# A change to a kernel

A Trainium2 kernel in raw Bass. Each change is traced through the code before it is run; then its result is given, and at the end why.

## The inputs

From the reference program:

~~~python
D_MODEL = 1024
BATCH = 1
SEQ = 256
DEPTH = 2
CHUNK = 64
Q_BLOCK = 128
ROPE_THETA = 10000.0
NORM_EPS = 1e-6
N_EVEN = (DEPTH + 1) // 2
N_ODD = DEPTH // 2
A_HEADS = D_MODEL // 128
A_HEAD_DIM = 64
A_LEFT_CHUNKS = 8
A_BAND = (A_LEFT_CHUNKS + 1) * CHUNK
A_MAX_REL = 256
A_WIDTH = A_HEADS * A_HEAD_DIM
B_HEADS = D_MODEL // 128
B_NOPE_DIM = 64
B_ROPE_DIM = 32
B_V_DIM = 64
B_Q_LORA = D_MODEL // 4
B_KV_LORA = D_MODEL // 8
B_WIDTH = B_HEADS * B_V_DIM
EVEN_IN = 3 * A_WIDTH + B_Q_LORA + B_KV_LORA + B_ROPE_DIM
EVEN_MIX = A_WIDTH + B_WIDTH
C_HEAD_DIM = 64
C_HEADS = D_MODEL // (2 * C_HEAD_DIM)
C_WIDTH = C_HEADS * 2 * C_HEAD_DIM
FF_DENSE = 2816
N_EXPERTS = 8
TOP_K = 2
FF_EXPERT = 3584
kernel_name = "hybrid_chunk_causal_relpos_mla_diffattn_moe"
_drawn_inputs = setup_inputs
def setup_inputs(seed: int = 0) -> dict:
    key = jax.random.key(seed)
    ks = iter(jax.random.split(key, 32))
    f32 = jnp.float32
    def w(shape, fan_in):
        return jax.random.normal(next(ks), shape, f32) * (fan_in ** -0.5)
    def gain(shape):
        return 1.0 + 0.02 * jax.random.normal(next(ks), shape, f32)
    x = jax.random.normal(next(ks), (BATCH, SEQ, D_MODEL), f32)
    offset = jax.random.randint(next(ks), (BATCH, 1), 0, 16, dtype=jnp.int32) * CHUNK
    positions = (offset + jnp.arange(SEQ, dtype=jnp.int32)[None, :]).astype(jnp.int32)
    return {
        "x": x,
        "positions": positions,
        "mix_norm_g": gain((DEPTH, D_MODEL)),
        "ffn_norm_g": gain((DEPTH, D_MODEL)),
        "w_in_even": w((N_EVEN, D_MODEL, EVEN_IN), D_MODEL),
        "rel_bias_a": 0.5 * jax.random.normal(next(ks), (N_EVEN, A_HEADS, 2 * A_MAX_REL + 1), f32),
        "q_norm_b": gain((N_EVEN, B_Q_LORA)),
        "w_uq_b": w((N_EVEN, B_Q_LORA, B_HEADS * (B_NOPE_DIM + B_ROPE_DIM)), B_Q_LORA),
        "kv_norm_b": gain((N_EVEN, B_KV_LORA)),
        "w_ukv_b": w((N_EVEN, B_KV_LORA, B_HEADS * (B_NOPE_DIM + B_V_DIM)), B_KV_LORA),
        "w_out_even": w((N_EVEN, EVEN_MIX, D_MODEL), EVEN_MIX),
        "w_in_odd": w((N_ODD, D_MODEL, 3 * C_WIDTH), D_MODEL),
        "lambda_q1": 0.1 * jax.random.normal(next(ks), (N_ODD, C_HEAD_DIM), f32),
        "lambda_k1": 0.1 * jax.random.normal(next(ks), (N_ODD, C_HEAD_DIM), f32),
        "lambda_q2": 0.1 * jax.random.normal(next(ks), (N_ODD, C_HEAD_DIM), f32),
        "lambda_k2": 0.1 * jax.random.normal(next(ks), (N_ODD, C_HEAD_DIM), f32),
        "subln_g": gain((N_ODD, 2 * C_HEAD_DIM)),
        "w_out_odd": w((N_ODD, C_WIDTH, D_MODEL), C_WIDTH),
        "w_gu_dense": w((N_EVEN, D_MODEL, 2 * FF_DENSE), D_MODEL),
        "w_down_dense": w((N_EVEN, FF_DENSE, D_MODEL), FF_DENSE),
        "w_router": w((N_ODD, D_MODEL, N_EXPERTS), D_MODEL),
        "w_gu_moe": w((N_ODD, N_EXPERTS, D_MODEL, 2 * FF_EXPERT), D_MODEL),
        "w_down_moe": w((N_ODD, N_EXPERTS, FF_EXPERT, D_MODEL), FF_EXPERT),
        "final_norm_g": gain((D_MODEL,)),
    }
def setup_inputs(seed=0):
    import zlib
    import numpy as np
    out = dict(_drawn_inputs(seed))
    spreads = {}
    factors = {'q_norm_b': 6.061, 'lambda_q2': 8.0, 'subln_g': 2.889, 'final_norm_g': 2.889}
    for name, (base, spread) in spreads.items():
        noise = np.random.default_rng([zlib.crc32(name.encode()), seed]).standard_normal(out[name].shape)
        drawn = base * np.exp(spread * noise) if base else spread * noise
        out[name] = __import__('jax').numpy.asarray(drawn.astype(out[name].dtype))
    for name, factor in factors.items():
        out[name] = (out[name] * factor).astype(out[name].dtype)
    return out
~~~

## The kernel

This version passes the check below. Parts that the changes do not touch are left out, as marked.

~~~python
import concourse.bass as bass
from concourse import mybir
from contextlib import ExitStack
import numpy as np
P = 128
D = 1024
S = 256
TT = S // P
KB = D // P
EVEN_IN = 1952
A_HEADS, A_DH, A_REL = 8, 64, 513
B_HEADS, B_NOPE, B_ROPE, B_V = 8, 64, 32, 64
B_QK = B_NOPE + B_ROPE
B_QL, B_KVL = 256, 128
C_HEADS, C_DH, C_DV = 8, 64, 128
FF_DENSE = 2816
# ... lines 17 to 20 left out
B_SCALE = B_QK ** -0.5
C_SCALE = C_DH ** -0.5
LAMBDA_INIT = 0.8 - 0.6 * float(np.exp(-0.3))
CH = 512
MAX_PASS = N_EXP + 3
C_ID, C_TRI, C_ONES, C_IOTA = 0, 128, 256, 384
# ... lines 27 to 29 left out
RAW, SPLIT = 6, 3
T_IN0, T_UQ, T_UKV, T_IN0V, T_OUT0 = 0, 6, 7, 8, 10
T_FFN = 14
N_FULL = FF_DENSE // CH
T_IN1 = T_FFN + 6 * N_FULL + 3
T_OUT1 = T_IN1 + 12
# ... lines 36 to 43 left out
def build(nc, a):
    F, R, I32 = mybir.dt.float32, mybir.dt.float32r, mybir.dt.int32
# ... lines 46 to 58 left out
    with ctx:
        def sb(name, shape, dt=F, where=ctx):
            return where.enter_context(nc.sbuf_tensor(name, shape, dt))
        def sem(name):
            return ctx.enter_context(nc.semaphore(name))
# ... lines 64 to 74 left out
        xn = sb("xn", [P, TT, D])
# ... lines 76 to 80 left out
        minus_half = sb("minus_half", [P, 32])
        ssq = sb("ssq", [P, 32])
        ms = sb("ms", [P, 32])
        rstd = sb("rstd", [P, 32])
# ... lines 85 to 88 left out
        rden = sb("rden", [P, 24, 4])
# ... lines 90 to 92 left out
        ident = consts[:, C_ID:C_ID + P]
# ... lines 94 to 100 left out
        g_sub = small_g[:, B_QL + B_KVL:]
        with ExitStack() as reuse:
            xhi = sb("xhi", [P, KB, S], R, reuse)
            xlo = sb("xlo", [P, KB, S], R, reuse)
# ... lines 105 to 108 left out
        with ExitStack() as reuse:
            proj = sb("proj", [P, TT, EVEN_IN], F, reuse)
# ... lines 111 to 116 left out
            with ExitStack() as again:
                lat = sb("lat", [P, TT, B_QL + B_KVL], F, again)
# ... lines 119 to 123 left out
            probs = [sb(f"probs{i}", [P, 384], F, reuse) for i in range(2)]
# ... lines 125 to 130 left out
        with ExitStack() as reuse:
# ... lines 132 to 139 left out
            diff = [sb(f"diff{i}", [P, 384], F, reuse) for i in range(2)]
            diffT = [sb(f"diffT{i}", [P, 384], F, reuse) for i in range(2)]
# ... lines 142 to 168 left out
        ps = ctx.enter_context(nc.psum_tensor("ps", [P, 8, CH], F))
        s_x = sem("x_loaded")
        s_consts, s_small, s_bias_in, s_lam_in, s_wr_in, s_pos = [sem(n) for n in (
            "consts_loaded", "small_gains_loaded", "bias_loaded", "lambda_loaded", "router_loaded", "positions_loaded")]
        s_gain = [sem(f"gain_loaded{i}") for i in range(2)]
        s_rows, s_gfull, s_gT, s_fr = [sem(n) for n in ("gain_rows_loaded", "gains_transposed", "gains_ready", "constants_rounded")]
        s_raw = [sem(f"raw_loaded{i}") for i in range(RAW)]
        s_hi, s_lo, s_used = sem("hi_ready"), sem("lo_ready"), sem("tile_used")
        full = [sem(f"bank_full{i}") for i in range(8)]
        free = [sem(f"bank_free{i}") for i in range(8)]
        s_sq, s_ms, s_rstd, s_xn = [sem(n) for n in ("squares_summed", "mean_ready", "rstd_ready", "normed")]
        s_hiT, s_loT = sem("left_hi_ready"), sem("left_lo_ready")
        s_dve, s_pool, s_const = sem("vector_step"), sem("pool_step"), sem("exponent_set")
        s_lat, s_rope, s_bias = [sem(n) for n in ("latents_normed", "rotated_b", "bias_masked")]
        s_trig, s_sin, s_lam = sem("angles_ready"), sem("sines_ready"), sem("lambda_terms")
        s_sc, s_nm, s_exp, s_diff = [sem(n) for n in ("scores_full", "maxima_ready", "exponentials_ready", "difference_ready")]
# ... lines 185 to 190 stand in the diff
        s_logT, s_logS = sem("logitsT_full"), sem("logitsT_ready")
        s_wr, s_log, s_dlt, s_ex, s_cho, s_rank, s_order = [sem(n) for n in (
            "router_split", "logits_full", "second_minus_first", "second_exp", "choice_ready", "ranks_full", "passes_ready")]
        s_tok, s_tlo = sem("tokens_hi"), sem("tokens_split")
        m_sel, m_aux, m_auxr, m_x, m_xhi, m_xlo, m_act, m_h, m_t, m_thi, m_tr, m_yhi, m_ylo, m_acc, m_add = [
            sem(n) for n in (
# ... lines 197 to 199 left out
        last_acc, last_add = sem("last_scatter_full"), sem("last_scatter_added")
        s_fin, s_out = sem("final_normed"), sem("stored")
        use, uses, fulls = {}, [0] * 8, [0] * 8
        def plan(key, bank, counted=True):
# ... lines 204 to 206 left out
        def plan_left(stage):
            for g in range(4):
                plan(("left", stage, g), 4 + g % 2, counted=False)
# ... lines 210 to 215 left out
        UNITS0, UNITS = A_HEADS + B_HEADS, A_HEADS + B_HEADS + C_HEADS
# ... lines 217 to 227 left out
        plan_heads("kA", 2)
        plan_columns("in0", 2, 1)
# ... lines 230 to 236 stand in the diff
        before_ffn = list(uses)
        plan_left(3)
        for c in range(6):
            plan_columns("in1", c, c % 2)
            if c == 2:
                plan_heads("qC", 4)
# ... lines 243 to 249 stand in the diff
        before_moe = list(uses)
        def wait_full(eng, key):
            eng.wait_ge(full[use[key][0]], use[key][1] + 1)
        def wait_free(eng, key):
            eng.wait_ge(free[use[key][0]], use[key][2] + 1)
        def bank(key):
            return ps[:, use[key][0], :]
        def spread(ap, shape, axis):
            return ap.unsqueeze(axis).to_broadcast(shape)
        def raw_count(n):
            return 16 * (n // RAW + 1)
        def width_of(n):
            return {0: 1664, 1: 1664, T_UQ: 1536, T_UKV: 1024}.get(n, 2048)
# ... lines 263 to 272 stand in the diff
        @block.sync
        def _(sp):
            for t in range(TT):
                sp.dma_start(h[:, t, :], a["x"][0, t * P:(t + 1) * P, :]).then_inc(s_x, 16)
            def load(n, dst_shape, src):
# ... lines 278 to 280 left out
                dst = raw[n % RAW][:, 0:k * m].rearrange("p (k m) -> p k m", k=k)
                sp.dma_start(dst, src).then_inc(s_raw[n % RAW], 16)
            for i, c in enumerate(IN0_ORDER[:3]):
                width = min(CH, EVEN_IN - c * CH)
# ... lines 285 to 296 left out
            with sp.Fori(1, N_FULL) as j:
                for r in range(6):
                    n = T_FFN + 4 + r
                    sp.wait_ge(s_lo, (j - 1) * 6 + (n - RAW + 1))
                    dst = raw[n % RAW][:, :].rearrange("p (k m) -> p k m", k=4)
                    if r < 4:
                        half, b = r // 2, r % 2
                        src = w_gu[:, 4 * b:4 * b + 4, ds(j * CH + half * FF_DENSE, CH)]
                    else:
                        src = w_dn[:, ds(j * 4 - 4, 4), (r - 4) * CH:(r - 3) * CH]
# ... lines 307 to 309 left out
            for half in range(2):
                at = half * FF_DENSE + N_FULL * CH
# ... lines 312 to 321 left out
            def expert_tiles(first, e):
                def put(i, src):
                    sp.wait_ge(s_lo, first + (i - RAW + 1))
                    n_slot = (T_MOE + i) % RAW
                    dst = raw[n_slot][:, :].rearrange("p (k m) -> p k m", k=4)
# ... lines 327 to 333 left out
                with sp.Fori(1, M_CH) as j:
                    for r in range(6):
                        sp.wait_ge(s_lo, (j - 1) * 6 + first + (4 + r - RAW + 1))
                        n_slot = (T_MOE + 4 + r) % RAW
                        dst = raw[n_slot][:, :].rearrange("p (k m) -> p k m", k=4)
                        src = gu(r // 2, r % 2, j * CH) if r < 4 else dn(j * 4 - 4, r - 4)
# ... lines 340 to 353 left out
        def _(act):
# ... lines 355 to 360 left out
            act.dma_start(small_g[:, B_QL:B_QL + B_KVL],
                          a["kv_norm_b"][0:1, :].to_broadcast([P, B_KVL])).then_inc(s_small, 16)
            act.dma_start(g_sub, a["subln_g"][0:1, :].to_broadcast([P, C_DV])).then_inc(s_small, 16)
# ... lines 364 to 366 left out
            def split(n):
# ... lines 368 to 371 left out
                nc.scalar.activation(whi[n % SPLIT][:, 0:w], raw[n % RAW][:, 0:w], ACT.Copy).then_inc(s_hi, 1)
            def upto(n):
                while done[0] <= n:
                    split(done[0])
                    done[0] += 1
            def squares(k):
# ... lines 378 to 385 stand in the diff
                            col = G_COL[GAIN[stage]] + 2 * g + i
                            last = nc.scalar.activation(xhi[:, 2 * g + i, :], bank(("left", stage, g))[:, i * S:(i + 1) * S],
                                                        ACT.Copy, scale=gT[:, col:col + 1])
                        last.then_inc(s_hiT, 1)
                        continue
                    nc.scalar.activation(xhi[:, 2 * g:2 * g + 2, :], bank(("left", stage, g)).rearrange(
                        "p (k s) -> p k s", k=2), ACT.Copy).then_inc(s_hiT, 1)
            def copy_out(key, dst, src=None, scale=1.0):
                nc.scalar.activation(dst, bank(key) if src is None else src, ACT.Copy,
                                     scale=scale).then_inc(free[use[key][0]], 1)
            def scale_of(k, t):
                return rstd[:, 2 * k + t:2 * k + t + 1]
            def heads_hi(name, dst, groups):
                for g in range(groups):
                    wait_full(act, (name, g))
                    nc.scalar.activation(dst[:, 2 * g:2 * g + 2, :].rearrange("p k s -> p (k s)"), bank((name, g)),
                                         ACT.Copy).then_inc(s_qkhi, 1)
            act.wait_ge(s_consts, 16)
# ... lines 404 to 428 stand in the diff
                copy_out(("in0", 0, t), proj[:, t, 0:CH], scale=scale_of(MIX0, t))
            wait_full(act, "lat0")
            nc.scalar.activation(lhi[:, 0:2, :], bank("lat0").rearrange("p (k s) -> p k s", k=2), ACT.Copy).then_inc(s_hiT, 1)
            wait_full(act, "lat1")
            nc.scalar.activation(lhi[:, 2, :], bank("lat1")[:, 0:S], ACT.Copy).then_inc(s_hiT, 1)
# ... lines 434 to 437 left out
            act.wait_ge(s_used, T_IN0 + 6)
# ... lines 439 to 448 left out
            for c in range(2):
                for t in range(TT):
                    src = bank(("ukv", c, t)).rearrange("p (a b) -> p a b", a=4)
# ... lines 452 to 464 left out
            def exponentials(u):
# ... lines 466 to 468 left out
                if u >= UNITS0 + 2:
                    act.wait_ge(s_diff, u - UNITS0 - 1)
                for m in range(1 if u < UNITS0 else 2):
                    for t, (c0, c1) in enumerate(((0, 128), (128, 384))):
                        col = 2 * m + t
                        src = biased[u % 2][:, c0:c1] if u < A_HEADS else ps[:, 2 * (u % 2) + m, c0:c1]
                        dst = probs[u % 2][:, c0:c1] if u < UNITS0 else probs1[u % 2][:, m, c0:c1]
                        last = nc.scalar.activation(
                            dst, src, ACT.Exp, bias=nmx[:, u, col:col + 1],
                            scale=1.0 if u < A_HEADS else B_SCALE if u < UNITS0 else C_SCALE,
                            accum_out=den[:, u, col:col + 1])
                last.then_inc(s_exp, 1)
            def probs_out(u, dst):
                act.wait_ge(s_ptf, u + 1)
# ... lines 483 to 494 stand in the diff
            upto(T_FFN + 3)
            def silu(j, width):
                for t in range(TT):
                    last = nc.scalar.activation(act_g[:, t, 0:width], ps[:, t, 0:width], ACT.Silu, scale=scale_of(FFN0, t))
                last.then_inc(f_act, 1)
            def hid_hi(j, k=4):
                act.wait_ge(f_t, j + 1)
                nc.scalar.activation(hidhi[:, 0:k, :], ps[:, 4:6, :].rearrange("p b (k s) -> p (b k) s", k=2)[:, 0:k, :],
                                     ACT.Copy).then_inc(f_hhi, 1)
            act.wait_ge(s_used, T_FFN + 2)
            act.wait_ge(s_rstd, RSTD[FFN0])
# ... lines 506 to 535 left out
            nc.scalar.activation(wrhi[:], wr[:], ACT.Copy).then_inc(s_wr, 1)
# ... lines 537 to 539 left out
            act.wait_ge(s_used, T_IN1 + 10)
            act.wait_ge(s_rstd, RSTD[MIX1])
# ... lines 542 to 544 left out
            upto(T_IN1 + 13)
            act.wait_ge(s_used, T_IN1 + 12)
            for t in range(TT):
# ... lines 548 to 568 stand in the diff
            left_hi(5)
            squares(FFN1)
            upto(T_MOE + 2)
            for t in range(TT):
                act.wait_ge(s_xn, t + 1)
                nc.scalar.activation(thi[:, t, :], xn[:, t, :], ACT.Copy).then_inc(s_tok, 1)
            act.wait_ge(s_dlt, 1)
            nc.scalar.activation(rs[:, 5, :], rs[:, 4, :], ACT.Exp).then_inc(s_ex, 1)
            def gathered_hi(p):
                act.wait_ge(m_x, p + 1)
                nc.scalar.activation(xghi[:], ps[:, 6:8, :].rearrange("p b (k s) -> p (b k) s", k=4),
                                     ACT.Copy).then_inc(m_xhi, 1)
            def output_hi(p):
                act.wait_ge(m_auxr, p + 1)
                act.wait_ge(s_used, p * M_TILES + (T_MOE + M_TILES))
                nc.scalar.activation(yhi[:], ps[:, 3:5, :].rearrange("p b n -> p (b n)"), ACT.Copy,
                                     scale=gslot[:, 0:1]).then_inc(m_yhi, 1)
# ... lines 586 to 627 left out
        def _(pool):
            steps = [0]
            def step(i):
                i.then_inc(s_pool, 1)
# ... lines 632 to 648 stand in the diff
                step(pool.tensor_copy(cc[:, :, cols], trig[:, 2, :, 16:48]))
                step(pool.tensor_scalar(ss[:, :, cols], trig[:, 3, :, 16:48], 2.0 * half - 1.0, None, ALU.mult))
            settle()
# ... lines 652 to 661 left out
            for t in range(TT):
                for half in range(2):
                    at = B_NOPE + 16 * half
                    pool.tensor_copy(kB[:, t, :, at:at + 16],
                                     spread(ropeB[:, 2 * half, t, :], [P, B_HEADS, 16], 1)).then_inc(s_rope, 1)
# ... lines 667 to 669 left out
            for t in range(TT):
# ... lines 671 to 675 left out
                pool.tensor_tensor(x1, ropeQ[:, 0, :, :], ropeQ[:, 1, :, :], ALU.subtract).then_inc(s_rope, 1)
                pool.tensor_tensor(x2, ropeQ[:, 2, :, :], ropeQ[:, 3, :, :], ALU.add).then_inc(s_rope, 1)
                pool.wait_ge(s_rope, 4 + 2 * (t + 1))
            rsqrt(3, 2 * FFN0, 2)
            rsqrt(4, 2 * MIX1, 2)
            pool.wait_ge(s_rstd, 4)
            for table in (cc, ss):
# ... lines 683 to 691 stand in the diff
            def step(i):
                i.then_inc(s_dve, 1)
                steps[0] += 1
            def settle():
                dve.wait_ge(s_dve, steps[0])
            def upto(n):
                while done[0] <= n:
                    m = done[0]
                    dve.wait_ge(s_hi, m + 1)
                    w = width_of(m)
                    dve.tensor_tensor(wlo[m % SPLIT][:, 0:w], raw[m % RAW][:, 0:w], whi[m % SPLIT][:, 0:w].bitcast(F),
# ... lines 703 to 709 stand in the diff
                mean(2 * k, 2, D).then_inc(s_ms, 1)
            def norm(k, gains, done_sem):
                dve.wait_ge(s_rstd, RSTD[k])
                dve.wait_ge(s_gain[gains], 16)
# ... lines 714 to 721 stand in the diff
                        for i in range(2):
                            col = G_COL[GAIN[stage]] + 2 * g + i
                            last = dve.scalar_tensor_tensor(xlo[:, 2 * g + i, :], bank(key)[:, i * S:(i + 1) * S], gT[:, col:col + 1],
                                                            xhi[:, 2 * g + i, :].bitcast(F), ALU.mult, ALU.subtract)
                        last.then_inc(s_loT, 1)
                        continue
                    dve.tensor_tensor(xlo[:, 2 * g:2 * g + 2, :], bank(key).rearrange("p (k s) -> p k s", k=2),
                                      xhi[:, 2 * g:2 * g + 2, :].bitcast(F), ALU.subtract).then_inc(s_loT, 1)
            def heads_lo(name, dst, groups, first):
                for g in range(groups):
                    dve.wait_ge(s_qkhi, first + g + 1)
                    dve.tensor_tensor(dst[1][:, 2 * g:2 * g + 2, :].rearrange("p k s -> p (k s)"), bank((name, g)),
                                      dst[0][:, 2 * g:2 * g + 2, :].rearrange("p k s -> p (k s)").bitcast(F),
                                      ALU.subtract).then_inc(free[use[(name, g)][0]], 1)
            def add_columns(stage, c):
                for t in range(TT):
                    part = h[:, t, c * CH:(c + 1) * CH]
# ... lines 739 to 745 stand in the diff
            dve.wait_ge(s_consts, 16)
            dve.wait_ge(s_pos, 16)
            step(dve.tensor_copy(pos_f[:], pos_i[:]))
            settle()
# ... lines 750 to 770 left out
            for t in range(TT):
                for i, (c0, c1) in enumerate(((0, B_QL), (B_QL, B_QL + B_KVL))):
                    col = LAT + 2 * t + i
# ... lines 774 to 783 left out
            for i in range(2):
                last = dve.tensor_tensor_reduce(out=lam_in[:, 2 * i, :], in0=lam_in[:, 2 * i, :], in1=lam_in[:, 2 * i + 1, :],
                                                scale=1.0, scalar=0.0, op0=ALU.mult, op1=ALU.add, accum_out=lam[:, i:i + 1])
# ... lines 787 to 798 left out
            def maxima(u):
                dve.wait_ge(s_sc, u + 1)
                if u < A_HEADS:
                    if u >= 2:
                        dve.wait_ge(s_exp, u - 1)
# ... lines 804 to 809 left out
                for m in range(maps):
                    for t, (c0, c1) in enumerate(((0, 128), (128, 384))):
                        col = 2 * m + t
                        src = biased[u % 2][:, c0:c1] if u < A_HEADS else ps[:, 2 * (u % 2) + m, c0:c1]
                        step(dve.reduce_max(mx[:, u, col:col + 1], src, AX.X))
# ... lines 815 to 835 stand in the diff
            upto(15)
            dve.wait_ge(s_used, T_OUT0 + 4)
            add_columns("out0", 1)
            left_lo(2)
# ... lines 840 to 935 left out
            def difference(u):
                dve.wait_ge(s_exp, u + 1)
# ... lines 938 to 945 left out
                for t, (c0, c1) in enumerate(((0, 128), (128, 384))):
                    last = dve.scalar_tensor_tensor(diff[u % 2][:, c0:c1], probs1[u % 2][:, 0, c0:c1], rden[:, u, t:t + 1],
                                                    scaled2[:, c0:c1], ALU.mult, ALU.subtract)
                last.then_inc(s_diff, 1)
                dve.wait_ge(s_diff, u - UNITS0 + 1)
# ... lines 951 to 975 stand in the diff
            dve.wait_ge(s_used, T_OUT1 + 4)
            add_columns("out1", 1)
            upto(T_MOE)
            left_lo(5)
# ... lines 980 to 982 left out
            for t in range(TT):
                dve.wait_ge(s_tok, t + 1)
                dve.tensor_tensor(tlo[:, t, :], xn[:, t, :], thi[:, t, :].bitcast(F), ALU.subtract).then_inc(s_tlo, 1)
# ... lines 986 to 990 left out
            dve.tensor_copy(logT[:], ps[0:N_EXP, 0, 0:S]).then_inc(s_logS, 1)
# ... lines 992 to 996 left out
            src = logit
# ... lines 998 to 1130 left out
        def _(pe):
            def three(out, left, right, start, stop):
                for i, (l, r) in enumerate(((0, 0), (0, 1), (1, 0))):
                    last = pe.matmul(out, left[l], right[r], start=start and i == 0, stop=stop and i == 2)
                return last
            def tile(n, k, m):
                return [w[n % SPLIT][:, 0:k * m].rearrange("p (k m) -> p k m", k=k) for w in (whi, wlo)]
# ... lines 1138 to 1143 stand in the diff
                        pe.wait_ge(free[b], n)
            def transposes(key, blocks):
                acquire(key)
# ... lines 1147 to 1150 left out
            def left_operand(stage, src, source=None, counts=()):
                for g in range(4):
                    if g % 2 == 0 and counts:
                        pe.wait_ge(source, counts[g // 2])
                    prior = LEFT[stage] - 4 + g - 2
                    if g >= 2:
                        pe.wait_ge(s_loT, prior + 1)
                    key = ("left", stage, g)
# ... lines 1159 to 1170 stand in the diff
                        for k in range(4):
                            kb = 4 * b + k
                            last = three(bank((stage, c, t))[:, 0:width],
                                         [x[:, kb, t * P:(t + 1) * P] for x in (xhi, xlo)],
                                         [x[:, k, :] for x in w], kb == 0, kb == KB - 1)
                    last.then_inc(s_used, 1)
            pe.wait_ge(s_consts, 16)
            pe.wait_ge(s_rows, 32)
            pe.transpose(ps[:, 0, 0:4 * KB], gain_rows[:, :], ident[0:4 * KB, 0:4 * KB]).then_inc(s_gfull, 1)
# ... lines 1180 to 1186 stand in the diff
            transposes("lat1", [lat[:, t, B_QL:B_QL + B_KVL] for t in range(TT)])
            columns("in0", 1, T_IN0 + 4)
            pe.wait_ge(s_loT, 6)
# ... lines 1190 to 1220 left out
            def scores(u):
                if u >= 2:
                    pe.wait_ge(s_exp, u - 1)
                for m in range(1 if u < UNITS0 else 2):
                    if u < A_HEADS:
                        rows = slice(64 * (u % 2), 64 * (u % 2) + 64)
# ... lines 1227 to 1229 left out
                    else:
                        rows = slice(64 * m, 64 * m + 64)
# ... lines 1232 to 1234 left out
                    for t in range(TT):
                        c0, c1 = ((0, 128), (128, 384))[t]
# ... lines 1237 to 1239 left out
                        else:
                            last = three(out, [x[:, t * P:(t + 1) * P] for x in q], [x[:, 0:c1 - c0] for x in k],
                                         t == 0 or not masked, not masked)
                    if masked:
# ... lines 1244 to 1250 stand in the diff
                for i in range(3):
                    last = pe.transpose(ps[:, 4 + u % 2, i * P:(i + 1) * P], src[:, i * P:(i + 1) * P], ident)
# ... lines 1253 to 1266 stand in the diff
            scores(1)
# ... lines 1268 to 1278 stand in the diff
                for t in range(TT):
                    for k in range(kb):
                        last = three(ps[:, b + t, 0:width], [x[:, first + k, t * P:(t + 1) * P] for x in (xhi, xlo)],
                                     [x[:, k, :] for x in w], first + k == 0, first + k == KB - 1)
                last.then_inc(s_used, 1)
            def hid_transposes(j, k=4):
                pe.wait_ge(f_h, j + 1)
                for i in range(k):
                    for t in range(TT):
                        at = (2 * (i % 2) + t) * P
                        last = pe.transpose(ps[:, 4 + i // 2, at:at + P], hid[:, t, i * P:(i + 1) * P], ident)
                last.then_inc(f_t, 1)
            for r in range(4):
                if r < 2:
                    pe.wait_ge(s_loT, LEFT[2] - 2 + 2 * r)
# ... lines 1294 to 1337 left out
            for i in range(4):
                half, t = i // 2, i % 2
                pe.wait_ge(f_add, 4 * LAST + i - 1)
                for k in range(2):
                    last = three(ps[:, 6 + t, :], [x[:, k, t * P:(t + 1) * P] for x in (hidhi, hidlo)],
                                 [x[:, k, half * CH:(half + 1) * CH] for x in w], k == 0, k == 1)
# ... lines 1344 to 1350 stand in the diff
                    for g in range(4):
                        transposes((name, g), [rotated[:, t, k * P:(k + 1) * P]
                                               for k in (2 * g, 2 * g + 1) for t in range(TT)])
            all_read(before_units1)
            scores(UNITS0)
            scores(UNITS0 + 1)
# ... lines 1357 to 1367 stand in the diff
            for k in range(KB):
                last = three(ps[0:N_EXP, 0, 0:S], [wrhi[:, k, :], wrlo[:, k, :]], [x[:, k, :] for x in (xhi, xlo)],
# ... lines 1370 to 1397 left out
            def expert_pass(p, first):
                def ready(i, turns=0):
# ... lines 1400 to 1478 left out
    at = C_FREQ
# ... lines 1480 to 1500 left out
~~~

## The check

Each version is built for the chip and then run in the instruction-level simulator with its race detector on. The run must end, and the outputs must be finite and agree with the reference within bounds. A version can fail by a data race, a semaphore race, a deadlock, NaN or inf, wrong values, a read of memory that it has not written, or a refusal by the build. The simulator fills memory that was never written with NaN and refuses most reads of bytes that still belong to an earlier tile.

## Change 1, to the kernel above

~~~diff
--- before.py
+++ after.py
@@ -185,6 +185,8 @@
         s_ptf, s_pT, s_of, s_mix = [sem(n) for n in ("probsT_full", "probsT_ready", "head_full", "head_out")]
         s_qkhi, s_tab = sem("heads_hi_ready"), sem("tables_scaled")
         s_rot, s_sqc, s_sub = sem("rotated_c"), sem("head_squares"), sem("heads_normed")
+        s_prn = sem("probs_over_sum")
+        c_t, c_hi, c_lo = sem("headT_full"), sem("headT_hi"), sem("headT_lo")
         s_res = sem("residual_added")
         f_act, f_h, f_t, f_hhi, f_ht, f_d, f_add = [sem(n) for n in (
             "ffn_silu", "ffn_hidden", "ffn_hidT_full", "ffn_hidT_hi", "ffn_hidT_ready", "ffn_down_full", "ffn_down_added")]
@@ -230,7 +232,6 @@
         plan_heads("qB", 4)
         plan_heads("kB", 4)
         before_units0 = list(uses)
-        plan_left(1)
         plan_columns("out0", 0, 0)
         plan_columns("out0", 1, 1)
         plan_left(2)
@@ -243,7 +244,6 @@
             if c == 4:
                 plan_heads("kC", 4)
         before_units1 = list(uses)
-        plan_left(4)
         plan_columns("out1", 0, 0)
         plan_columns("out1", 1, 1)
         plan_left(5)
@@ -263,10 +263,10 @@
         MIX0, FFN0, MIX1, FFN1, FINAL = range(5)
         LAT, SUBLN = 10, 16
         SQ = {MIX0: 2, FFN0: 8, MIX1: 10, FFN1: 12, FINAL: 14}
-        LEFT = {0: 4, 1: 10, 2: 14, 3: 18, 4: 22, 5: 26}
+        LEFT = {0: 4, 1: 10, 2: 14, 3: 18, 5: 22}
         GAIN = {0: MIX0, 2: FFN0, 3: MIX1, 5: FFN1}
         G_COL = {MIX0: 0, MIX1: KB, FFN0: 2 * KB, FFN1: 3 * KB}
-        RSTD = {MIX0: 1, FFN0: 3, MIX1: 4, FFN1: 6, FINAL: 7}
+        RSTD = {MIX0: 1, FFN0: 3, MIX1: 4, FFN1: 5 + C_HEADS, FINAL: 6 + C_HEADS}
         LAST = N_FULL
         T_LAST = T_FFN + 6 * N_FULL - 2
         block = ctx.enter_context(nc.Block())
@@ -378,8 +378,8 @@
                 for t in range(TT):
                     nc.scalar.activation(xn[:, t, :], h[:, t, :], ACT.Square,
                                          accum_out=ssq[:, 2 * k + t:2 * k + t + 1]).then_inc(s_sq, 1)
-            def left_hi(stage):
-                for g in range(4):
+            def left_hi(stage, groups=range(4)):
+                for g in groups:
                     wait_full(act, ("left", stage, g))
                     if stage in GAIN:
                         for i in range(2):
@@ -404,25 +404,29 @@
             nc.scalar.activation(ident_r[:], ident, ACT.Copy)
             nc.scalar.activation(mask_r[:], mask, ACT.Copy).then_inc(s_fr, 1)
             act.wait_ge(s_gT, 1)
-            left_hi(0)
+            left_hi(0, (0, 1))
+            upto(0)
+            left_hi(0, (2, 3))
+            upto(1)
             squares(MIX0)
+            upto(3)
+            act.wait_ge(s_used, T_IN0 + 2)
+            act.wait_ge(s_rstd, RSTD[MIX0])
+            for t in range(TT):
+                copy_out(("in0", 3, t), proj[:, t, 1536:EVEN_IN], bank(("in0", 3, t))[:, 0:416], scale_of(MIX0, t))
+            for t in range(TT):
+                wait_free(act, ("in0", 3, t))
+            for t in range(TT):
+                for c0, c1 in ((0, B_QL), (B_QL, B_QL + B_KVL)):
+                    col = LAT + 2 * t + (c0 > 0)
+                    nc.scalar.activation(lat[:, t, c0:c1], proj[:, t, 1536 + c0:1536 + c1], ACT.Square,
+                                         accum_out=ssq[:, col:col + 1]).then_inc(s_sq, 1)
+            upto(4)
             for hd in range(A_HEADS):
                 row = a["rel_bias_a"][0, hd:hd + 1, P + 1:P + 1 + S]
                 act.dma_start(bias[:, hd, :], bass.AP(row.tensor, row.offset, [[1, P], [1, S]])).then_inc(s_bias_in, 16)
             for i, name in enumerate(("lambda_q1", "lambda_k1", "lambda_q2", "lambda_k2")):
                 act.dma_start(lam_in[:, i, :], a[name][0:1, :].to_broadcast([P, C_DH])).then_inc(s_lam_in, 16)
-            upto(3)
-            act.wait_ge(s_used, T_IN0 + 2)
-            act.wait_ge(s_rstd, RSTD[MIX0])
-            for t in range(TT):
-                copy_out(("in0", 3, t), proj[:, t, 1536:EVEN_IN], bank(("in0", 3, t))[:, 0:416], scale_of(MIX0, t))
-            for t in range(TT):
-                wait_free(act, ("in0", 3, t))
-            for t in range(TT):
-                for c0, c1 in ((0, B_QL), (B_QL, B_QL + B_KVL)):
-                    col = LAT + 2 * t + (c0 > 0)
-                    nc.scalar.activation(lat[:, t, c0:c1], proj[:, t, 1536 + c0:1536 + c1], ACT.Square,
-                                         accum_out=ssq[:, col:col + 1]).then_inc(s_sq, 1)
             upto(5)
             act.wait_ge(s_used, T_IN0 + 4)
             for t in range(TT):
@@ -483,12 +487,19 @@
                 if u >= 2:
                     act.wait_ge(s_of, u - 1)
                 nc.scalar.activation(dst[u % 2][:, :], ps[:, 4 + u % 2, 0:384], ACT.Copy).then_inc(s_pT, 1)
+            def left1_hi(groups):
+                for g in groups:
+                    act.wait_ge(s_mix, 4 * g + 4)
+                    nc.scalar.activation(xhi[:, 2 * g:2 * g + 2, :].rearrange("p k s -> p (k s)"),
+                                         xn[:, g // 2, g % 2 * CH:(g % 2 + 1) * CH], ACT.Copy).then_inc(s_hiT, 1)
             exponentials(0)
             for u in range(UNITS0):
                 if u + 1 < UNITS0:
                     exponentials(u + 1)
                 probs_out(u, probsT)
-            left_hi(1)
+                if u == UNITS0 - 2:
+                    left1_hi((0, 1, 2))
+            left1_hi((3,))
             upto(15)
             left_hi(2)
             squares(FFN0)
@@ -548,21 +559,25 @@
                 copy_out(("in1", 5, t), vC[:, t, CH:2 * CH], scale=scale_of(MIX1, t))
             upto(T_OUT1 + 2)
             exponentials(UNITS0)
-            for u in range(UNITS0, UNITS):
+            for i in range(C_HEADS + 3):
+                u = UNITS0 + i
                 if u + 1 < UNITS:
                     exponentials(u + 1)
-                probs_out(u, diffT)
-                for v in ([u - 1] if u > UNITS0 else []) + ([u] if u == UNITS - 1 else []):
-                    act.wait_ge(s_mix, v + 1)
-                    if v > UNITS0:
-                        act.wait_ge(s_sqc, v - UNITS0)
+                if u < UNITS:
+                    probs_out(u, diffT)
+                if 0 <= i - 1 < C_HEADS:
+                    hd = i - 1
+                    act.wait_ge(s_mix, u)
+                    if hd:
+                        act.wait_ge(s_sqc, hd)
                     for t in range(TT):
-                        hd = v - UNITS0
                         col = SUBLN + C_HEADS * t + hd
                         last = nc.scalar.activation(junk[:, t, :], xn[:, t, hd * C_DV:(hd + 1) * C_DV], ACT.Square,
                                                     accum_out=ssq[:, col:col + 1])
                     last.then_inc(s_sqc, 1)
-            left_hi(4)
+                if 0 <= i - 3:
+                    act.wait_ge(c_t, i - 2)
+                    nc.scalar.activation(xhi[:, i - 3, :], ps[:, 6 + (i - 3) % 2, S:2 * S], ACT.Copy).then_inc(c_hi, 1)
             act.dma_start(gain[0][:], a["ffn_norm_g"][1:2, :].to_broadcast([P, D])).then_inc(s_gain[0], 16)
             act.dma_start(gain[1][:], a["final_norm_g"].rearrange("(a n) -> a n", a=1).to_broadcast([P, D])).then_inc(s_gain[1], 16)
             upto(T_MOE)
@@ -632,17 +647,18 @@
                 steps[0] += 1
             def settle():
                 pool.wait_ge(s_pool, steps[0])
-            def rsqrt(count, c0, n):
+            def rsqrt(count, c0, n, stride=1):
+                cols = slice(c0, c0 + (n - 1) * stride + 1, stride)
                 pool.wait_ge(s_ms, count)
-                pool.tensor_tensor(rstd[:, c0:c0 + n], ms[:, c0:c0 + n], minus_half[:, 0:n], ALU.pow).then_inc(s_rstd, 1)
+                pool.tensor_tensor(rstd[:, cols], ms[:, cols], minus_half[:, 0:n], ALU.pow).then_inc(s_rstd, 1)
             pool.memset(minus_half[:], -0.5).then_inc(s_const, 1)
             pool.wait_ge(s_const, 1)
             rsqrt(1, 0, 2)
+            rsqrt(2, LAT, 4)
             pool.wait_ge(s_bias_in, 16 * A_HEADS)
             pool.wait_ge(s_consts, 16)
             pool.tensor_tensor(bias[0:64, :, 0:64], bias[0:64, :, 0:64],
                                spread(mask[0:64, :], [64, A_HEADS, 64], 1), ALU.add).then_inc(s_bias, 1)
-            rsqrt(2, LAT, 4)
             pool.wait_ge(s_sin, 2)
             for half in range(2):
                 cols = slice(32 * half, 32 * half + 32)
@@ -683,9 +699,10 @@
                 for t in range(TT):
                     pool.tensor_scalar(table[:, t, :], table[:, t, :], rstd[:, 2 * MIX1 + t:2 * MIX1 + t + 1], None,
                                        ALU.mult).then_inc(s_tab, 1)
-            rsqrt(5, SUBLN, 16)
-            rsqrt(6, 2 * FFN1, 2)
-            rsqrt(7, 2 * FINAL, 2)
+            for hd in range(C_HEADS):
+                rsqrt(5 + hd, SUBLN + hd, TT, C_HEADS)
+            rsqrt(5 + C_HEADS, 2 * FFN1, 2)
+            rsqrt(6 + C_HEADS, 2 * FINAL, 2)
         @block.vector
         def _(dve):
             done, steps = [0], [0]
@@ -703,7 +720,8 @@
                                       ALU.subtract).then_inc(s_lo, 1)
                     done[0] += 1
             def mean(c0, n, width, stride=1):
-                return dve.tensor_scalar(ms[:, c0:c0 + n * stride:stride], ssq[:, c0:c0 + n * stride:stride],
+                cols = slice(c0, c0 + (n - 1) * stride + 1, stride)
+                return dve.tensor_scalar(ms[:, cols], ssq[:, cols],
                                          1.0 / width, EPS, ALU.mult, ALU.add)
             def rstd_of(k):
                 dve.wait_ge(s_sq, SQ[k])
@@ -714,8 +732,8 @@
                 for t in range(TT):
                     dve.scalar_tensor_tensor(xn[:, t, :], h[:, t, :], rstd[:, 2 * k + t:2 * k + t + 1], gain[gains][:, :],
                                              ALU.mult, ALU.mult).then_inc(done_sem, 1)
-            def left_lo(stage):
-                for g in range(4):
+            def left_lo(stage, groups=range(4)):
+                for g in groups:
                     dve.wait_ge(s_hiT, LEFT[stage] - 3 + g)
                     key = ("left", stage, g)
                     if stage in GAIN:
@@ -739,7 +757,9 @@
                     dve.tensor_tensor(part, part, bank((stage, c, t)), ALU.add).then_inc(s_res, 1)
             dve.wait_ge(s_gfull, 1)
             dve.tensor_copy(gT[:], ps[:, 0, 0:4 * KB]).then_inc(s_gT, 1)
-            left_lo(0)
+            left_lo(0, (0, 1))
+            upto(0)
+            left_lo(0, (2, 3))
             upto(1)
             rstd_of(MIX0)
             upto(2)
@@ -815,21 +835,34 @@
                 settle()
                 scale = 1.0 if u < A_HEADS else B_SCALE if u < UNITS0 else C_SCALE
                 dve.tensor_scalar(nmx[:, u, 0:2 * maps], mx[:, u, 0:2 * maps], -scale, None, ALU.mult).then_inc(s_nm, 1)
-            def head_out(u):
+            def over_sum(u):
+                dve.wait_ge(s_exp, u + 1)
                 step(dve.reciprocal(rden[:, u, 0:2], den[:, u, 0:2]))
                 settle()
-                dve.wait_ge(s_of, u + 1)
-                for t in range(TT):
-                    last = dve.tensor_scalar(xn[:, t, 64 * u:64 * u + 64], ps[:, 6 + u % 2, 64 * t:64 * t + 64],
-                                             rden[:, u, t:t + 1], None, ALU.mult)
-                last.then_inc(s_mix, 1)
+                for t, (c0, c1) in enumerate(((0, 128), (128, 384))):
+                    last = dve.tensor_scalar(probs[u % 2][:, c0:c1], probs[u % 2][:, c0:c1], rden[:, u, t:t + 1], None, ALU.mult)
+                last.then_inc(s_prn, 1)
+            def left1_lo(groups):
+                for g in groups:
+                    dve.wait_ge(s_hiT, LEFT[1] - 3 + g)
+                    dve.tensor_tensor(xlo[:, 2 * g:2 * g + 2, :].rearrange("p k s -> p (k s)"),
+                                      xn[:, g // 2, g % 2 * CH:(g % 2 + 1) * CH],
+                                      xhi[:, 2 * g:2 * g + 2, :].rearrange("p k s -> p (k s)").bitcast(F),
+                                      ALU.subtract).then_inc(s_loT, 1)
             maxima(0)
             maxima(1)
+            over_sum(0)
             for u in range(UNITS0):
+                if u + 1 < UNITS0:
+                    over_sum(u + 1)
                 if u + 2 < UNITS0:
                     maxima(u + 2)
-                head_out(u)
-            left_lo(1)
+                if u == UNITS0 - 1:
+                    left1_lo((0, 1, 2))
+                dve.wait_ge(s_of, u + 1)
+                rows, at = slice(64 * (u % 2), 64 * (u % 2) + 64), u // 2 % 4 * S
+                dve.tensor_copy(xn[rows, u // 8, at:at + S], ps[rows, 6 + u % 2, 0:S]).then_inc(s_mix, 1)
+            left1_lo((3,))
             upto(13)
             dve.wait_ge(s_used, T_OUT0 + 2)
             add_columns("out0", 0)
@@ -951,25 +984,31 @@
             maxima(UNITS0)
             maxima(UNITS0 + 1)
             difference(UNITS0)
-            for u in range(UNITS0, UNITS):
+            for i in range(C_HEADS + 3):
+                u = UNITS0 + i
                 if u + 1 < UNITS:
                     difference(u + 1)
                 if u + 2 < UNITS:
                     maxima(u + 2)
-                dve.wait_ge(s_of, u + 1)
-                hd = u - UNITS0
-                dve.tensor_copy(xn[:, :, hd * C_DV:(hd + 1) * C_DV],
-                                ps[:, 6 + u % 2, 0:2 * C_DV].rearrange("p (t d) -> p t d", t=TT)).then_inc(s_mix, 1)
-            dve.wait_ge(s_sqc, C_HEADS)
-            mean(SUBLN, 16, C_DV).then_inc(s_ms, 1)
-            dve.wait_ge(s_rstd, 5)
-            for t in range(TT):
-                heads = xn[:, t, :].rearrange("p (a b) -> p a b", a=C_HEADS)
-                scale = spread(rstd[:, SUBLN + 8 * t:SUBLN + 8 * t + 8], [P, C_HEADS, C_DV], 2)
-                step(dve.tensor_tensor(heads, heads, scale, ALU.mult))
-                settle()
-                dve.tensor_tensor(heads, heads, spread(g_sub, [P, C_HEADS, C_DV], 1), ALU.mult).then_inc(s_sub, 1)
-            left_lo(4)
+                if 0 <= i - 2 < C_HEADS:
+                    hd = i - 2
+                    dve.wait_ge(s_rstd, RSTD[MIX1] + 1 + hd)
+                    for t in range(TT):
+                        head = xn[:, t, hd * C_DV:(hd + 1) * C_DV]
+                        col = SUBLN + C_HEADS * t + hd
+                        last = dve.scalar_tensor_tensor(head, head, rstd[:, col:col + 1], g_sub, ALU.mult, ALU.mult)
+                    last.then_inc(s_sub, 1)
+                if u < UNITS:
+                    dve.wait_ge(s_of, u + 1)
+                    dve.tensor_copy(xn[:, :, i * C_DV:(i + 1) * C_DV],
+                                    ps[:, 6 + u % 2, 0:2 * C_DV].rearrange("p (t d) -> p t d", t=TT)).then_inc(s_mix, 1)
+                if 0 <= i - 1 < C_HEADS:
+                    dve.wait_ge(s_sqc, i)
+                    mean(SUBLN + i - 1, TT, C_DV, C_HEADS).then_inc(s_ms, 1)
+                if 0 <= i - 3:
+                    dve.wait_ge(c_hi, i - 2)
+                    dve.tensor_tensor(xlo[:, i - 3, :], ps[:, 6 + (i - 3) % 2, S:2 * S], xhi[:, i - 3, :].bitcast(F),
+                                      ALU.subtract).then_inc(c_lo, 1)
             upto(T_OUT1 + 3)
             dve.wait_ge(s_used, T_OUT1 + 2)
             add_columns("out1", 0)
@@ -1138,6 +1177,8 @@
             def acquire(key):
                 if use[key][2]:
                     pe.wait_ge(free[use[key][0]], use[key][2])
+            def halves(stage):
+                return s_loT, LEFT[stage] - 2, LEFT[stage]
             def all_read(counts):
                 for b, n in enumerate(counts):
                     if n:
@@ -1159,12 +1200,14 @@
                     for i, (k, t) in enumerate(((2 * g, 0), (2 * g, 1), (2 * g + 1, 0), (2 * g + 1, 1))):
                         last = pe.transpose(ps[:, use[key][0], i * P:(i + 1) * P], src[:, t, k * P:(k + 1) * P], ident)
                     last.then_inc(full[use[key][0]], 1)
-            def columns(stage, c, n, width=CH, left=None):
+            def columns(stage, c, n, width=CH, left=None, between=None):
                 for t in range(TT):
                     acquire((stage, c, t))
                 for b in range(2):
-                    if left is not None:
-                        pe.wait_ge(s_loT, LEFT[left] - 2 + 2 * b)
+                    if b and between:
+                        between()
+                    if left:
+                        pe.wait_ge(left[0], left[1 + b])
                     pe.wait_ge(s_lo, n + b + 1)
                     w = tile(n + b, 4, width)
                     for t in range(TT):
@@ -1180,7 +1223,7 @@
             pe.wait_ge(s_x, 16 * TT)
             left_operand(0, h)
             pe.wait_ge(s_gT, 1)
-            columns("in0", 3, T_IN0, 416, left=0)
+            columns("in0", 3, T_IN0, 416, left=halves(0))
             columns("in0", 0, T_IN0 + 2)
             pe.wait_ge(s_lat, 4)
             transposes("lat0", [lat[:, t, k * P:(k + 1) * P] for k in range(2) for t in range(TT)])
@@ -1244,7 +1287,14 @@
                         last = pe.matmul(ps[:, b, 0:CH].rearrange("p (t c) -> p t c", t=TT)[:, :, 64:128], ident_r[:],
                                          spread(mask_r[:], [P, TT, 64], 1), start=False, stop=True)
                 last.then_inc(s_sc, 1)
-            def unit(u, src, value, width, ready, count, last_unit):
+            def headT(hd):
+                pe.wait_ge(s_sub, hd + 1)
+                if hd >= 2:
+                    pe.wait_ge(c_lo, hd - 1)
+                for t in range(TT):
+                    last = pe.transpose(ps[:, 6 + hd % 2, S + t * P:S + (t + 1) * P], xn[:, t, hd * C_DV:(hd + 1) * C_DV], ident)
+                last.then_inc(c_t, 1)
+            def unit(u, src, value, ready, count, last_unit):
                 pe.wait_ge(ready, count)
                 if u >= 2:
                     pe.wait_ge(s_pT, u - 1)
@@ -1253,14 +1303,21 @@
                 last.then_inc(s_ptf, 1)
                 if u + 2 < last_unit:
                     scores(u + 2)
+                if u >= UNITS0 + 3:
+                    headT(u - UNITS0 - 3)
                 pe.wait_ge(s_pT, u + 1)
                 if u >= 2:
                     pe.wait_ge(s_mix, u - 1)
                 out = ps[:, 6 + u % 2, :]
                 dst = probsT if u < UNITS0 else diffT
-                pe.matmul(out[:, 0:width], dst[u % 2][:, 0:P], value(0), start=True, stop=True)
-                pe.matmul(out[:, width:2 * width], dst[u % 2][:, P:2 * P], value(0), start=True, stop=False)
-                pe.matmul(out[:, width:2 * width], dst[u % 2][:, 2 * P:3 * P], value(1), start=False, stop=True)\
+                if u < UNITS0:
+                    out = out[64 * (u % 2):64 * (u % 2) + 64, :]
+                    pe.matmul(out[:, 0:S], value(0), dst[u % 2][:, 0:S], start=True, stop=False)
+                    pe.matmul(out[:, P:S], value(1), dst[u % 2][:, S:S + P], start=False, stop=True).then_inc(s_of, 1)
+                    return
+                pe.matmul(out[:, 0:C_DV], dst[u % 2][:, 0:P], value(0), start=True, stop=True)
+                pe.matmul(out[:, C_DV:2 * C_DV], dst[u % 2][:, P:2 * P], value(0), start=True, stop=False)
+                pe.matmul(out[:, C_DV:2 * C_DV], dst[u % 2][:, 2 * P:3 * P], value(1), start=False, stop=True)\
                     .then_inc(s_of, 1)
             all_read(before_units0)
             scores(0)
@@ -1268,11 +1325,9 @@
             for u in range(UNITS0):
                 def value(t):
                     return proj[:, t, 1024 + 64 * u:1088 + 64 * u] if u < A_HEADS else vB[:, t, u - A_HEADS, :]
-                unit(u, probs[u % 2], value, 64, s_exp, u + 1, UNITS0)
-            pe.wait_ge(s_mix, UNITS0)
-            left_operand(1, xn)
+                unit(u, probs[u % 2], value, s_prn, u + 1, UNITS0)
             for c in range(2):
-                columns("out0", c, T_OUT0 + 2 * c, left=None if c else 1)
+                columns("out0", c, T_OUT0 + 2 * c, left=None if c else halves(1))
             left_operand(2, h, s_res, (2, 4))
             def dense(n, b, first, width=CH, kb=4):
                 w = tile(n, kb, width)
@@ -1344,7 +1399,7 @@
                 last.then_inc(f_d if i < 3 else s_used, 1)
             left_operand(3, h, f_add, (4 * LAST + 2, 4 * LAST + 4))
             for c in range(6):
-                columns("in1", c, T_IN1 + 2 * c, left=None if c else 3)
+                columns("in1", c, T_IN1 + 2 * c, left=None if c else halves(3))
                 if c in (2, 4):
                     name, c0 = ("qC", 0) if c == 2 else ("kC", 2)
                     pe.wait_ge(s_rot, 2 * c0 + 4)
@@ -1357,11 +1412,16 @@
             for u in range(UNITS0, UNITS):
                 def value(t):
                     return vC[:, t, C_DV * (u - UNITS0):C_DV * (u - UNITS0 + 1)]
-                unit(u, diff[u % 2], value, C_DV, s_diff, u - UNITS0 + 1, UNITS)
-            pe.wait_ge(s_sub, TT)
-            left_operand(4, xn)
+                unit(u, diff[u % 2], value, s_diff, u - UNITS0 + 1, UNITS)
+            headT(C_HEADS - 3)
+            def last_heads():
+                headT(C_HEADS - 2)
+                headT(C_HEADS - 1)
             for c in range(2):
-                columns("out1", c, T_OUT1 + 2 * c, left=None if c else 4)
+                if c == 0:
+                    columns("out1", c, T_OUT1, left=(c_lo, C_HEADS // 2, C_HEADS), between=last_heads)
+                else:
+                    columns("out1", c, T_OUT1 + 2)
             left_operand(5, h, s_res, (6, 8))
             pe.wait_ge(s_loT, LEFT[5])
             pe.wait_ge(s_wr, 2)
~~~

### Trace

1. Hunks in order.
- Semaphores `s_prn`, `c_t`, `c_hi`, `c_lo` are added. `plan_left(1)` and `plan_left(4)` go.
- `LEFT` loses stage 4 and `LEFT[5]` becomes 22. `RSTD[FFN1]`=13, `RSTD[FINAL]`=14.
- ACT: `left_hi` takes groups; the start is reordered with `upto(0)`, `upto(1)`, `upto(4)`; the bias and lambda DMAs move later.
- ACT: `left1_hi` copies `xn` to `xhi`. The odd loop runs 11 trips with squares at lag 1 and `xhi` copies at lag 3.
- Pool: strided `rsqrt`, the LAT one moved before the bias work, and eight per-head calls.
- DVE: `mean` slice, `over_sum`, transposed head copies, `left1_lo`, and an 11-trip odd loop.
- PE: `halves`, `between`, `headT` into banks 6 and 7 columns 256:512, even heads with `value` stationary, and the two `left_operand` calls removed.

2. Do the left counters still agree? `s_hiT` gets 4 from stage 0 and 2 from `lat0`/`lat1`. `left1_hi` then gives 7 to 10, and `left1_lo` waits `LEFT[1] - 3 + g` = 7 to 10. Stages 2 and 3 end at 14 and 18. Stage 4 now signals `c_hi`/`c_lo`, so stage 5 ends at 22. `left_operand(5)` at g=2 waits `s_loT` 19, the first stage 5 increment. `full[4]`/`full[5]` lose both the planned and the actual increments, so they match.

3. Can the start deadlock? ACT does groups 0 and 1, split 0, groups 2 and 3; DVE does the same order, waiting `s_hi` 1 for its `upto(0)`. PE group 2 waits for the first `s_loT`, which needs only group 0. ACT's `upto(3)` reuses a `whi` slot after tile 0 is used, and DVE supplies that tile's low part earlier. Pool's LAT `rsqrt` now precedes the bias wait; the printed DVE lines before the LAT mean wait on no bias. Lines 750 to 770 are left out. `s_rstd` order stays 1, 2, 3, 4.

4. Even unit arithmetic. probsT holds t=0 in 0:128, and t=1 in 128:256 (keys 0 to 127) and 256:384 (keys 128 to 255). `pe.matmul(out[:, 0:S], value(0), dst[u % 2][:, 0:S], start=True...)` gives [64, 256]; the second adds `value(1)` times 256:384 into P:S with `start=False`. That is the causal product, already transposed. Odd u writes partitions 64:128, a legal column start. The first matmul sets the bits of both 32-partition quadrants in columns 0:256, so the second accumulates.

5. Layout. u=0 goes to rows 0:64 of `xn[.., 0, 0:256]`; u=7 to rows 64:128, at=768; u=15 to plane 1, at=768. Group g=3 reads `xn[:, 1, 512:1024]`, blocks 6 and 7, units 12 to 15, after `s_mix` 16. Normalisation now lies in `probs`, per query row, with `rden[:, u, t]` over the right columns, so the value is unchanged.

6. Is `probs` ordered? `over_sum(u)` waits `s_exp` u+1, settles the reciprocal and increments `s_prn`; PE transposes after `s_prn` u+1. The guard before exponential u+2 overwrites the slot is in lines 466 to 468, left out. At the start, over_sum(0) and (1) need only the first two exponentials; maxima(2) needs scores(2) in unit(0), which needs `s_prn` 1. At u=15, DVE waits for `left1_hi` groups 0 to 2. ACT issues them after probs_out(14) with `s_mix` 12 already due, so there is no cycle.

7. Were the old `xhi` readers finished? ACT writes `xhi` after `s_ptf` 15. PE matmuls complete in program order, as the Trainium skill's TensorE page states, so the in0 columns are done. DVE follows through `s_hiT`.

8. Odd loop. At i=0, DVE copies head 0. At i=1 it waits `s_sqc` 1 and mean takes columns 16 and 24, giving `s_ms` 5; Pool gives `s_rstd` 5. At i=2 DVE waits `RSTD[MIX1]+1+0` = 5 and gives `s_sub` 1. At i=3, unit 19 does headT(0), ACT waits `c_t` 1, DVE waits `c_hi` 1. At i=7, headT(4). After the loop comes headT(5), used at i=8. Heads 6 and 7 come from `last_heads`, used at i=9 and 10. FFN1 follows at `s_ms` 13, matching `RSTD`. Slices end at 24+hd+1, at most 32, in bounds.

9. Does `between` deadlock? Block b=0 waits `c_lo` 4 and `s_lo` T_OUT1+1 before headT(6), while DVE at i=9 waits for `c_hi` 7. That requires DVE to have split tile T_OUT1 before its loop. ACT prints `upto(T_OUT1 + 2)` before its loop, and DVE needs `upto(T_OUT1 + 3)` only after. The DVE call itself would lie in lines left out, so nothing printed shows a hang. For b=1, PE waits `c_lo` 8.

10. Banks 6 and 7. headT(hd) writes columns 256:512 of bank 6+hd%2 during unit 19+hd. Unit 18+hd put its output in columns 0:256 of that bank, and DVE copies it at i=hd+2 after giving `s_sub` hd+1. Does PE wait for that copy? `headT` waits only `s_sub` and `c_lo`; the wait on `s_mix` u-1 comes after it and covers only unit u-2. So no semaphore separates the copy from headT in one bank. The bytes are disjoint. Between them PE does three transposes and, up to unit 21, `scores(u+2)` and its waits, while the copy is 256 elements long. The PSUM page warns of a collision by bank and quadrant, so this is a real exposure if the two overlap or if ordering is judged per bank.

11. The same question for the `xlo` read of columns 256:512 against unit 20+hd's output matmul. ACT's read is ordered by `s_pT`, since the copy precedes probs_out. DVE's read has no such wait, but the matmul needs transposes, scores and probs_out first. Byte-wise reuse by headT(hd+2) is guarded by `c_lo` hd+1.

12. Later reuse. Squares of FFN1 overwrite `xn` after `left_hi(5)`, long after headT(7). out1 banks 0 and 1 held scores(22), whose exponential precedes `s_diff` 8. In-place head scaling waits for `s_rstd`, hence for ACT's square.

13. Weighing: counters, layout and byte ordering close on the printed lines. The riskiest access is headT beside the DVE copy in one bank, disjoint in bytes and separated in time by transposes and, up to unit 21, scores, but not by a semaphore. The hidden DVE `upto` is a smaller doubt. The forecast is a pass, with a bank conflict as the main alternative.

Verdict before the run: it passes the check (chance of passing: 62 in 100).

### Result

The version failed with a data race.

~~~text
PsumBankConflict: PSUM bank conflict (core 0): PE WRITE(ps) and the earlier DVE READ(ps) both use PSUM bank 6, partitions 0-31, and nothing orders them: the earlier instruction is DVE instruction #394 and engine PE is only synchronized with DVE instructions through #393.
Prior Instruction I-1993 : DVE TensorCopy wait:S[head_full]>=19 out=[dt.float32@xn_set+256:[[2048, 128], [1024, 2], [1, 128]]] in=[dt.float32@ps_set+3072:[[4096, 128], [1, 256]]]  update:S[head_out]++1
Current Instruction I-4210 :  PE Matmult wait:S[heads_normed]>=1 out=[dt.float32@ps_set+3328:[[4096, 128], [1, 128]]] in=[dt.float32@consts_sb_set:[[640, 128], [1, 128]], dt.float32@xn_set:[[2048, 128], [1, 128]]] start_tensor_calc=True stop_tensor_calc=True is_transpose=True tile_size=(128, 128) tile_position=(0, 0) 
~~~

## Trying a fix

Step 10 found this: DVE #394, waiting `head_full>=19`, copies unit 18 from bank 6; headT(0), waiting `heads_normed>=1`, writes there. headT must await that copy's `s_mix`. Step 11's `xlo` read is equally unordered before the next output matmul; raising headT's `c_lo` count covers it.

~~~diff
--- before.py
+++ after.py
@@ -1290,6 +1290,7 @@
             def headT(hd):
                 pe.wait_ge(s_sub, hd + 1)
-                if hd >= 2:
-                    pe.wait_ge(c_lo, hd - 1)
+                pe.wait_ge(s_mix, min(UNITS0 + hd + 3, UNITS))
+                if hd:
+                    pe.wait_ge(c_lo, hd)
                 for t in range(TT):
                     last = pe.transpose(ps[:, 6 + hd % 2, S + t * P:S + (t + 1) * P], xn[:, t, hd * C_DV:(hd + 1) * C_DV], ident)
~~~

For headT(0), `s_mix` 19 is the copy of unit 18; the count stops at 24, the last copy. In unit 19+hd, `c_lo` hd ends the read of head hd-1 before the output matmul reuses its bank. Both counts come from the DVE trip before, fed by earlier PE work, so no cycle shows. The likely early DVE split of tile T_OUT1 rests on left-out lines and remains the main risk. Chance of passing: 84 in 100.

The patched version passed the check.

The run confirms the patch on the check; the patched version was not run on a chip. It cures the printed fault. The `c_lo` count, which no run tested alone, also closes the `xlo` read in units 20 to 23. For `headT(5)` to `headT(7)` it adds more order than needed: no output matmul follows, and each now waits for the preceding head's split in the other bank. The forecast's doubt over left-out lines brought no failure.

## Why change 1 failed

The rule, from the check's message and the Trainium skill's PSUM page, is that two engines using one bank and quadrant need an ordering, whatever the columns. Before the change, banks 6 and 7 took only head outputs here, each behind `pe.wait_ge(s_mix, u - 1)`; the transposes of the odd stage's head outputs came after all heads, in the banks that `plan_left` gave them.

A run on a chip can be harmed: that page measured `PSUM_COLLISION` at disjoint columns too, and `s_sub` releases PE just before the copy.

The trace in hindsight. Step 10 wrote "no semaphore separates the copy from headT in one bank", then step 13 treated the conflict as an alternative because transposes and `scores(u+2)` lie between. That spacing is no guard. PE may have finished all of it and be parked on `pe.wait_ge(s_sub, hd + 1)`, and DVE raises `s_sub` immediately before it issues the copy. The printed order in the DVE loop showed this, and the PSUM page's rule of guarding by bank and quadrant made disjoint bytes irrelevant.

Step 11 set a second fault aside the same way. In the failing version, unit 20 waits for `s_pT` 21, which orders only ACT's read, and for `s_mix` 19, which covers only the unit 18 copy. Neither covers DVE's `xlo` read of head 0. In the patched version `headT(1)` in that unit waits for `c_lo` 1 before the output matmul. Step 13's finding that "counters, layout and byte ordering close" therefore did not support a pass, since the rule goes by bank and quadrant.

To carry over. When a change puts an access into spare columns of a PSUM bank that another engine uses in the same quadrant, find what orders the two: a semaphore raised by the earlier access, or by a later compute instruction or a drain of its engine, that the later access waits for, directly or through other engines. Disjoint columns and intervening work do not replace it.
